# A change to a kernel

A Trainium2 kernel in raw Bass. Each change is traced through the code before it is run; then its result is given, and at the end why.

## The inputs

From the reference program:

~~~python
D_MODEL = 1024
BATCH = 1
SEQ = 1024
DEPTH = 1
CTX_LEN = 256
GRID_W = 64
MIX_W = D_MODEL
GDN_W = MIX_W // 2
SGU_W = MIX_W - GDN_W
HEAD_DIM = 128
GDN_HEADS = GDN_W // HEAD_DIM
SGU_GROUP = 128
SGU_GROUPS = SGU_W // SGU_GROUP
SGU_CHUNK = 128
DELTA_CHUNK = 64
CONV_W = 3
N_EXPERTS = 32
TOP_K = 4
D_FF = D_MODEL
SWIGLU_LIMIT = 7.0
SWIGLU_ALPHA = 1.702
MOE_BLOCK = 128
NORM_EPS = 1e-6
QKV_COLS = 3 * GDN_W
STATE_COLS = QKV_COLS + 4 * GDN_HEADS
Z_END = STATE_COLS + GDN_W
U_END = Z_END + SGU_W
PROJ_COLS = U_END + SGU_W
kernel_name = "hybrid_gdn_sgu_moe_prefix_dit"
_drawn_inputs = setup_inputs
def setup_inputs(seed: int = 0) -> dict:
    key = jax.random.key(seed)
    ks = jax.random.split(key, 24)
    D = D_MODEL
    nrm = lambda k, shape, s: jax.random.normal(k, shape, jnp.float32) * s
    dt = jnp.exp(jax.random.uniform(ks[10], (DEPTH, 2, GDN_HEADS), jnp.float32,
                                    minval=math.log(1e-3), maxval=math.log(1e-1)))
    return {
        "x": nrm(ks[0], (BATCH, SEQ, D), 1.0),
        "c": nrm(ks[1], (BATCH, D), 1.0),
        "ctx": nrm(ks[2], (BATCH, CTX_LEN, D), 1.0),
        "c_ctx": nrm(ks[3], (D,), 1.0),
        "w_ada": nrm(ks[4], (DEPTH, D, 6 * D), D ** -0.5),
        "b_ada": nrm(ks[5], (DEPTH, 6 * D), 0.02),
        "norm_g": 1.0 + nrm(ks[6], (DEPTH, 4, D), 0.05),
        "w_in": nrm(ks[7], (DEPTH, D, PROJ_COLS), D ** -0.5),
        "conv_w": nrm(ks[8], (DEPTH, CONV_W, QKV_COLS), CONV_W ** -0.5),
        "a_log": jnp.log(jax.random.uniform(ks[9], (DEPTH, 2, GDN_HEADS), jnp.float32, minval=1.0, maxval=16.0)),
        "dt_bias": dt + jnp.log(-jnp.expm1(-dt)),
        "gdn_norm_g": 1.0 + nrm(ks[11], (DEPTH, HEAD_DIM), 0.05),
        "sgu_ln_g": 1.0 + nrm(ks[12], (DEPTH, SGU_GROUPS, SGU_GROUP), 0.05),
        "sgu_ln_b": nrm(ks[13], (DEPTH, SGU_GROUPS, SGU_GROUP), 0.02),
        "sgu_w": nrm(ks[14], (DEPTH, SGU_GROUPS, SGU_CHUNK, SGU_CHUNK), SGU_CHUNK ** -0.5),
        "sgu_b": 1.0 + nrm(ks[15], (DEPTH, SGU_GROUPS, SGU_CHUNK), 0.1),
        "w_out": nrm(ks[16], (DEPTH, MIX_W, D), MIX_W ** -0.5),
        "router_w": nrm(ks[17], (DEPTH, D, N_EXPERTS), D ** -0.5),
        "router_b": nrm(ks[18], (DEPTH, N_EXPERTS), 0.01),
        "w_gu": nrm(ks[19], (DEPTH, N_EXPERTS, D, 2 * D_FF), D ** -0.5),
        "b_gu": nrm(ks[20], (DEPTH, N_EXPERTS, 2 * D_FF), 0.02),
        "w_down": nrm(ks[21], (DEPTH, N_EXPERTS, D_FF, D), D_FF ** -0.5),
        "b_down": nrm(ks[22], (DEPTH, N_EXPERTS, D), 0.02),
    }
def setup_inputs(seed=0):
    import zlib
    import numpy as np
    out = dict(_drawn_inputs(seed))
    spreads = {}
    factors = {'sgu_ln_b': 2.713, 'b_gu': 6.06, 'b_down': 8.0}
    for name, (base, spread) in spreads.items():
        noise = np.random.default_rng([zlib.crc32(name.encode()), seed]).standard_normal(out[name].shape)
        drawn = base * np.exp(spread * noise) if base else spread * noise
        out[name] = __import__('jax').numpy.asarray(drawn.astype(out[name].dtype))
    for name, factor in factors.items():
        out[name] = (out[name] * factor).astype(out[name].dtype)
    return out
~~~

## The kernel

This version passes the check below. Parts that the changes do not touch are left out, as marked.

~~~python
import concourse.bass as bass
from concourse import mybir
from concourse.alu_op_type import AluOpType as ALU
from contextlib import ExitStack
F32 = mybir.dt.float32
BF16 = mybir.dt.bfloat16
F16 = mybir.dt.float16
I32 = mybir.dt.int32
U32 = mybir.dt.uint32
ACT = mybir.ActivationFunctionType
AX = mybir.AxisListType
P = 128
D = 1024
KD = D // P
SEQ, CTX = 1024, 256
NT = SEQ // P
NC = CTX // P
NA = NT + NC
TOK = SEQ + CTX
H = 4
DIRS = 2
ROW = 64
NE, TOPK = 32, 4
QKV = 3 * H * P
BA = 4 * H
Z0 = QKV + BA
U0 = Z0 + H * P
V0 = U0 + H * P
NADA = 6 * D // 512
EPS = 1e-6
HUGE = 1e30
LIMIT, ALPHA = 7.0, 1.702
WSCALE = 64.0
LINKS = {False: 6, True: 8}
LEVELS = 7
HOTS = 8
MAXB = SEQ * TOPK // P + NE - 1
SLOT = KD * 512
class Link:
    def __init__(self, eng, sem):
        self.eng, self.sem, self.n, self.base = eng, sem, 0, 0
    def __call__(self, ins):
        ins.then_inc(self.sem, 1)
        self.n += 1
        self.eng.wait_ge(self.sem, self.base + self.n)
    def turn(self, t, per):
        self.start, self.per, self.before = self.n, per, self.base
        self.base = t * per + (self.before + self.start)
        self.n = 0
    def end(self, turns):
        assert self.n == self.per, (self.n, self.per)
        self.base, self.n = self.before + self.start + turns * self.per, 0
class Event:
    def __init__(self, sem, per):
        self.sem, self.per = sem, per
    def ahead(self, eng):
        eng.sem_inc(self.sem, self.per)
    def now(self, eng, s, j):
        eng.wait_ge(self.sem, s * self.per + (self.per + j + 1))
    def before(self, eng, s, j):
        eng.wait_ge(self.sem, s * self.per + (j + 1))
def hybrid_block(nc, x, c, ctx_in, c_ctx, w_ada, b_ada, norm_g, w_in, conv_w, a_log, dt_bias,
# ... lines 63 to 65 left out
    with es:
        def sb(name, shape, dt=F32):
            return es.enter_context(nc.sbuf_tensor(name, shape, dt))
        def sem(name):
            return es.enter_context(nc.semaphore(name))
        W = sb("weights", [P, 6 * SLOT])
        HT = sb("hT", [P, KD * TOK])
        QK = sb("qkv", [P, 3 * H * TOK])
# ... lines 74 to 76 left out
        def slot(i):
            return W[:, i * SLOT:(i + 1) * SLOT]
# ... lines 79 to 96 left out
        ident = sb("ident", [P, P])
# ... lines 98 to 126 left out
        def carve(region, sizes):
            at, parts = 0, []
            for n in sizes:
                parts.append(region[:, at:at + n])
                at += n
            assert at <= region.shape[1], at
            return parts
# ... lines 134 to 181 left out
        x1_d = nc.dram_tensor("x1_scratch", (SEQ, D), F32, kind="Internal").ap()
        xn_d = nc.dram_tensor("xn_scratch", (SEQ, D), F32, kind="Internal").ap()
        y_d = nc.dram_tensor("y_scratch", (64 * P, D), F32, kind="Internal").ap()
        b3_d = nc.dram_tensor("b_gu_parts", (3, NE * 2 * D), BF16, kind="Internal").ap()
# ... lines 186 to 189 left out
        dn = [{n: pieces[2 * i + r] for i, n in enumerate(names)} for r in range(DIRS)]
        gst = sb("gst", [P, DIRS, H])
        bst = sb("bst", [P, DIRS, H])
        gs = sb("gs", [P, DIRS, 12])
        ge = sb("ge", [P, DIRS, 12])
        bg = sb("bg", [P, DIRS, H])
        ps = es.enter_context(nc.psum_tensor("ps", [P, 8, 512], F32))
# ... lines 197 to 227 left out
        s_rt = sem("head_norm_roots")
        s_sg = sem("sgu_products_done")
        s_sgf = sem("sgu_gated")
        s_cin = sem("conv_in_ready")
        s_cout = sem("conv_done")
        s_qkv = sem("qkv_ready")
        s_sq = sem("squares_ready")
        s_ss = sem("head_norms_summed")
        s_nrm = sem("qk_normed")
        s_g = sem("decays_ready")
        s_idle = sem("unread")
        e_st = Event(sem("chunk_staged"), 2)
        e_G = Event(sem("decay_sums_done"), 2)
        e_E = Event(sem("decay_differences_ready"), 2)
        e_D = Event(sem("decay_exponentials_ready"), 2)
        e_K = Event(sem("kk_products_done"), 2)
        e_A = Event(sem("a_ready"), 2)
        e_Q = Event(sem("qk_and_transposes_done"), 2)
        e_KV = Event(sem("keys_values_ready"), 2)
        e_B = Event(sem("level_blocks_ready"), 2 * LEVELS)
        e_qd = Event(sem("decayed_queries_ready"), 2)
        NL = LEVELS - 1
        e_P = Event(sem("level_first_product_done"), 2 * NL)
        e_Pc = Event(sem("level_first_product_copied"), 2 * NL)
        e_TP = Event(sem("level_second_product_done"), 2 * NL)
        e_T = Event(sem("inverse_transpose_ready"), 2 * LEVELS)
        e_X = Event(sem("inverse_turned"), 2 * NL)
        e_Xc = Event(sem("inverse_ready"), 2 * NL)
        e_u = Event(sem("u_and_w_done"), 2)
        e_uc = Event(sem("u_and_w_copied"), 2)
        e_ws = Event(sem("w_state_product_done"), 2)
        e_vn = Event(sem("new_values_ready"), 2)
        e_o = Event(sem("output_and_update_done"), 2)
        e_S = Event(sem("state_ready"), 2)
        s_ogate = sem("deltanet_done")
        s_zero = sem("zeros_ready")
        s_fill = sem("unused_rows_zeroed")
        s_wo = [sem(f"w_out_loaded{i}") for i in range(2)]
# ... lines 266 to 333 left out
        def chunk_of(s, r, out):
            if r == 0:
                return s
            return s * -1 + (NC + NA - 1 if out else NC - 1)
        def deltanet(eng, turn):
            with eng.Fori(0, NC) as s:
                turn(s, False)
            with eng.Fori(NC, NA) as s:
                turn(s, True)
        def spread(cols4):
            return cols4.unsqueeze(2).to_broadcast([P, H, P])
        def bank(r, i):
            return ps[:, 4 * r + i, :].rearrange("p (h q) -> p h q", h=H)
        block = es.enter_context(nc.Block())
        def rowvec(ap, n=P):
            return ap.partition_broadcast(n)
        stream = [w_ada[0, :, i * 512:(i + 1) * 512] for i in range(NADA)]
        stream += [w_in[0, :, o:o + 512] for o in (U0, V0, Z0, 0, 512, 1024)]
        NSTR = len(stream)
        STAGED = [q % 3 for q in range(NADA)] + [0, 3, 0, 3, 3, 3]
        def staged(q):
            a = slot(3 + STAGED[q]) if STAGED[q] < 3 else QK[:, 2 * H * TOK:2 * H * TOK + SLOT]
            return a.rearrange("p (k n) -> p k n", k=KD)
        def loads(q):
            return sum(STAGED[j] == STAGED[q] for j in range(q + 1))
        def chunk(q):
            return [W[:, (2 * (q % 3) + i) * SLOT // 2:(2 * (q % 3) + i + 1) * SLOT // 2].bitcast(F16)
                    .rearrange("p (k n) -> p k n", k=KD) for i in range(2)]
        SPANS = [(CTX, 512), (CTX + 512, 512), (0, CTX)]
        G_U, G_V, G_Z, G_QKV = 1, 9, 17, 25
        NG = G_QKV + 3 * 3 * H
        NQK = 3 * 2 * H
# ... lines 366 to 368 left out
        Y_BANK = [2, 6]
        def store_x1(sp, n):
            sp.wait_ge(s_x1, n + 1)
            sp.dma_start(x1_d[n * P:(n + 1) * P, :], x1[:, n % 2, :]).then_inc(s_x1s[n % 2], 16)
            sp.wait_ge(s_n2, n + 1)
            sp.dma_start(xn_d[n * P:(n + 1) * P, :], xn2[:, n % 2, :]).then_inc(s_n2s[n % 2], 16)
        @block.sync
        def _(sp):
# ... lines 377 to 389 left out
            sp.dma_start(y_d[first * P:, :].rearrange("(b p) d -> p b d", p=P),
                         zero.unsqueeze(1).to_broadcast([P, 64 - first, D])).then_inc(s_fill, 16)
            sp.wait_ge(s_fill, 16)
            sp.wait_ge(s_ogate, 1)
# ... lines 394 to 434 left out
        def _(pool):
# ... lines 436 to 457 left out
            pool.iota(idx_f[:, 0:1], pattern=[[0, 1]], base=0, channel_multiplier=0,
                      allow_small_or_imprecise_dtypes=True).then_inc(s_const, 1)
            pool.dma_start(wba[:], w_in[0, :, QKV:QKV + BA].rearrange("(k p) n -> p k n", p=P)).then_inc(s_x[3], 16)
            for i in range(NA):
                pool.wait_ge(s_hh, i + 1)
                pool.tensor_tensor(hl[:, :, i * P:(i + 1) * P], h32[i % 2], hh[:, :, i * P:(i + 1) * P],
                                   ALU.subtract).then_inc(s_hl, 1)
            for n in range(NT):
                pool.wait_ge(s_var, n + 1)
                link(pool.tensor_scalar(lrs[:], mv[:, :, 1], EPS, None, ALU.add))
                pool.tensor_tensor(lrs[:], lrs[:], mhalf[:, 0:H], ALU.pow).then_inc(s_lrs, 1)
            pool.wait_ge(s_g, 1)
            e_st.ahead(pool)
            e_B.ahead(pool)
            e_qd.ahead(pool)
            def turn(s, out):
                for r in range(DIRS):
                    d, n = dn[r], chunk_of(s, r, out)
                    e_Q.before(pool, s, r)
                    e_KV.before(pool, s, r)
                    pool.sem_inc(s_idle, 1)
                    e_qd.before(pool, s, r)
                    pool.sem_inc(s_idle, 1)
                    pool.tensor_copy(gst[:, r, :], gdec[:, bass.ds(n, 1), 4 * r:4 * r + 4].rearrange("p a h -> p (a h)"))
                    pool.tensor_copy(bst[:, r, :], beta[:, bass.ds(n, 1), 4 * r:4 * r + 4].rearrange("p a h -> p (a h)"))
                    pool.tensor_copy(d["kc"], qkvT[:, H:2 * H, bass.ds(n * P, P)])
                    if out:
                        pool.tensor_copy(d["qc"], qkvT[:, 0:H, bass.ds(n * P, P)])
                    pool.tensor_copy(d["vc"], qkvT[:, 2 * H:3 * H, bass.ds(n * P, P)]).then_inc(e_st.sem, 1)
                for l in range(LEVELS):
                    for r in range(DIRS):
                        d = dn[r]
                        if l == 0:
                            e_A.now(pool, s, r)
                            pool.sem_inc(s_idle, 1)
                        if l >= 3:
                            e_P.now(pool, s, 2 * (l - 3) + r)
                            pool.sem_inc(s_idle, 1)
                        elif l >= 1:
                            e_P.before(pool, s, 2 * (l + LEVELS - 4) + r)
                            pool.sem_inc(s_idle, 1)
                        mask = neg0 if l == 0 else same[:, l - 1, :]
                        dst = d["u"] if l == 0 else d["b%d" % (l % 2)]
                        if l == 0:
                            e_vn.before(pool, s, r)
                            pool.sem_inc(s_idle, 1)
                        m = mask[:] if l == 0 else mask
                        pool.tensor_tensor(dst, d["aT"], m.unsqueeze(1).to_broadcast([P, H, P]),
                                           ALU.mult).then_inc(e_B.sem, 1)
                        if l == 1 and out:
                            e_D.now(pool, s, r)
                            pool.sem_inc(s_idle, 1)
                            e_o.before(pool, s, r)
                            pool.sem_inc(s_idle, 1)
                            pool.tensor_tensor(d["qd"], d["qc"], d["eg"], ALU.mult).then_inc(e_qd.sem, 1)
                        elif l == 1:
                            pool.sem_inc(e_qd.sem, 1)
# ... lines 515 to 552 left out
            def gather(n):
                for k in range(TOPK):
                    rows_of = dest_i[:, n * TOPK + k:n * TOPK + k + 1].bitcast(U32)
                    pool.indirect_dma_start(out=yg[n % len(yg)][:, k, :], out_offset=None, in_=y_d,
                                            in_offset=bass.IndirectOffsetOnAxis(ap=rows_of, axis=0),
                                            bounds_check=64 * P - 1).then_inc(s_yg[n % len(yg)], 16)
            for n in range(len(yg)):
                gather(n)
            for n in range(NT):
# ... lines 562 to 565 left out
                if n % (NT // 2) == 0:
                    pool.wait_ge(s_x1l[n // (NT // 2)], 16 * NT // 2)
                pool.tensor_tensor(x1r[:, n, :], acc[:, n % 2, :], x1r[:, n, :], ALU.add).then_inc(s_fin, 1)
        def meta_wait(eng):
            eng.wait_ge(s_meta, 1)
            return meta[0:1, 128:129]
        @block.scalar
        def _(act):
            link = Link(act, s_act)
            def load_x(i):
                src = ctx_in[0, i * P:(i + 1) * P, :] if i < NC else x[0, (i - NC) * P:(i - NC + 1) * P, :]
                act.dma_start(xs[:, i % 2, :], src).then_inc(s_x[i % 2], 16)
# ... lines 578 to 590 left out
            for s in range(2):
                last = act.activation(cs[:, :, s], cols[:, 80 + 8 * s:88 + 8 * s], ACT.Silu)
                link(last)
            act.activation(csh[:, :, 0:2], cs[:], ACT.Copy).then_inc(s_cs, 1)
            def high_w(q):
                act.wait_ge(s_w[STAGED[q]], 16 * loads(q))
                if q >= 3:
                    act.wait_ge(s_wfree, q - 2)
                act.activation(chunk(q)[0], staged(q), ACT.Copy, scale=WSCALE).then_inc(s_whi, 1)
            def high_h(i):
                act.wait_ge(s_hA, i + 1)
                act.wait_ge(s_hV, i + 1)
                act.activation(hh[:, :, i * P:(i + 1) * P], h32[i % 2], ACT.Copy).then_inc(s_hh, 1)
            high_w(0)
            for q in range(NADA + 2):
                if q < NADA:
                    high_w(q + 1)
                if q < NADA:
                    act.wait_ge(s_ada, q + 1)
                    if q >= 2:
                        act.wait_ge(s_adaT, q - 1)
                    act.activation(modrow[0:4, q % 2, :], ps[0:4, q % 2, :], ACT.Copy).then_inc(s_adar, 1)
                if q == 1:
                    act.wait_ge(s_x[3], 16)
                    act.activation(wbah, wba[:], ACT.Copy, scale=WSCALE).then_inc(s_wb, 1)
                    act.wait_ge(s_colT, 2)
                    link(act.activation(sguT, ps[:, 7, :].rearrange("p (g q) -> p g q", g=H), ACT.Copy))
# ... lines 618 to 642 left out
            def take(g):
                act.wait_ge(s_pj, g + 1)
            take(0)
            act.activation(ba[:], ps[:, 0, 0:NA * BA].rearrange("p (n b) -> p n b", n=NA), ACT.Copy,
                           scale=1.0 / WSCALE).then_inc(s_pjf, 1)
            high_w(NADA + 2)
            for g in range(G_U, G_V):
                take(g)
                ct, half = (g - G_U) // 2, (g - G_U) % 2
                act.activation(uT[:, ct, half * 512:(half + 1) * 512], ps[:, g % 6, :],
                               ACT.Gelu_apprx_tanh, scale=1.0 / WSCALE).then_inc(s_pjf, 1)
            act.wait_ge(s_modA, 3)
            act.activation(beta[:], ba[:, :, 0:8], ACT.Sigmoid)
# ... lines 656 to 671 left out
            for g in range(G_Z, G_QKV):
                take(g)
                act.activation(zs[:, g - G_Z, :], ps[:, g % 6, :], ACT.Silu, scale=1.0 / WSCALE).then_inc(s_pjf, 1)
                if g == G_Z + 2:
                    high_w(NADA + 4)
# ... lines 677 to 692 left out
                    act.sem_inc(s_cin, 1)
                    act.sem_inc(s_pjf, 1)
                if m == 2:
                    high_w(NADA + 5)
                j = m - 1
                if 0 <= j < NG - G_QKV:
                    ct, (t0, n) = j // 3, SPANS[j % 3]
                    act.wait_ge(s_cout, j + 1)
                    act.activation(qkvT[:, ct, t0:t0 + n], conv_out[:, j % 2, 0:n], ACT.Silu).then_inc(s_qkv, 1)
                j = m - 2
                if 0 <= j < NQK:
                    ct, (t0, n) = j // 3, SPANS[j % 3]
                    act.wait_ge(s_qkv, j + 1)
                    if j == 0:
                        act.wait_ge(s_sgf, NT)
                    else:
                        act.wait_ge(s_ss, max(j - 1, 1))
                    act.activation(square[:, j % 2, 0:n], qkvT[:, ct, t0:t0 + n], ACT.Square).then_inc(s_sq, 1)
            for e in (e_D, e_Pc, e_Xc, e_uc):
                e.ahead(act)
            def turn(s, out):
                for r in range(DIRS):
                    d = dn[r]
                    e_E.now(act, s, r)
                    e_A.before(act, s, r)
                    if out:
                        e_qd.before(act, s, r)
                        act.activation(d["eg"], bank(r, 0), ACT.Exp)
                    act.activation(ge[:, r, :], gs[:, r, :], ACT.Exp)
                    act.activation(d["decay"], d["decay"], ACT.Exp).then_inc(e_D.sem, 1)
                for l in range(LEVELS):
                    for r in range(DIRS):
                        d = dn[r]
                        if l >= 1:
                            e_P.now(act, s, 2 * (l - 1) + r)
                            act.activation(d["prod"], bank(r, 0), ACT.Copy).then_inc(e_Pc.sem, 1)
                    for r in range(DIRS):
                        d = dn[r]
                        if l < NL:
                            e_X.now(act, s, 2 * l + r)
                            act.activation(d["t"], bank(r, 2), ACT.Copy).then_inc(e_Xc.sem, 1)
                for r in range(DIRS):
                    d = dn[r]
                    e_u.now(act, s, r)
                    act.activation(d["wT"], bank(r, 1), ACT.Copy)
                    act.activation(d["u"], bank(r, 0), ACT.Copy).then_inc(e_uc.sem, 1)
            deltanet(act, turn)
            act.wait_ge(s_ogate, 1)
            act.wait_ge(s_g1, 1)
            act.activation(g1row, ps[:, 6:8, :].rearrange("p b c -> p (b c)"), ACT.Copy).then_inc(s_g1c, 1)
            def o_roots(n):
                for h in range(H):
                    last = act.activation(junk2[:, 0:P], o_acc[:, n, h * P:(h + 1) * P], ACT.Square,
                                          accum_out=ssq[:, h:h + 1])
                    link(last)
                if n >= 1:
                    act.wait_ge(s_on, n)
                act.activation(rst[:, 0:H], ssq[:, 0:H], ACT.Sqrt, scale=1.0 / P, bias=eps_c[:, 0:1]).then_inc(s_os, 1)
                act.wait_ge(s_os, n + 1)
            def mix(n):
                act.wait_ge(s_oT, n + 1)
                act.activation(mixT[:, n % 2], ps[:, 0, :].rearrange("p (k t) -> p k t", k=H), ACT.Copy).then_inc(s_mx, 1)
            o_roots(0)
            o_roots(1)
            mix(0)
            mix(1)
            for n in range(NT):
                act.wait_ge(s_y, n + 1)
                b = Y_BANK[n % 2]
                link(act.activation(junk2, ps[:, b:b + 2, :].rearrange("p b c -> p (b c)"), ACT.Square,
                                    accum_out=ssq[:, 8:9]))
                act.activation(rst[:, 8:9], ssq[:, 8:9], ACT.Sqrt, scale=1.0 / D, bias=eps_c[:, 0:1]).then_inc(s_yr, 1)
                act.wait_ge(s_yr, n + 1)
                act.wait_ge(s_x1, n + 1)
                link(act.activation(junk2, x1[:, n % 2, :], ACT.Square, accum_out=ssq[:, 9:10]))
                act.activation(rst[:, 9:10], ssq[:, 9:10], ACT.Sqrt, scale=1.0 / D, bias=eps_c[:, 0:1]).then_inc(s_x1r, 1)
                act.wait_ge(s_x1r, n + 1)
                if n + 2 < NT:
# ... lines 771 to 786 left out
            def xT_copy(n):
                act.wait_ge(e_xgT.sem, n + 2)
                act.wait_ge(e_xl.sem, n + 1)
                for k in range(KD):
                    last = act.activation(xT[:, k, :], ps[:, k // 4, (k % 4) * P:(k % 4 + 1) * P], ACT.Identity,
                                          scale=sc2[:, k:k + 1], bias=modc[:, 24 + k, 0:1])
                last.then_inc(e_xa.sem, 1)
                act.wait_ge(e_xa.sem, n + 2)
                act.activation(xh, xT, ACT.Copy).then_inc(e_xh.sem, 1)
            def high(n, j):
                act.wait_ge(e_w[j].sem, n * 16 + 32)
                act.activation(wh[j], stage[j % 3].rearrange("p (k n) -> p k n", k=KD), ACT.Copy,
                               scale=WSCALE).then_inc(e_hi.sem, 1)
            for j in range(6):
                high(0, j)
                if j == 1:
                    xT_copy(0)
            with act.Fori(0, MAXB) as t:
                with act.If(t < nblk):
                    new = act.value_load(meta[0:1, bass.ds(t + 65, 1)], min_val=0, max_val=1)
                    def next_high(j):
                        with act.If(new > 0):
                            e_gu.now(act, t, j) if j < 4 else e_dn.now(act, t, j - 4)
                            high(t + 1, j)
                        with act.Else():
                            act.sem_inc(e_hi.sem, 1)
                    def sigmoid(j):
                        e_g.now(act, t, j)
                        act.activation(sig_n[:, j % 2, :], gate_n[:, j % 2, :], ACT.Sigmoid, scale=ALPHA).then_inc(e_sg.sem, 1)
                    def copy_T(j):
                        e_aT.now(act, t, j)
                        if j == 0:
                            e_dn.before(act, t, 1)
                        act.activation(ah[:, 2 * j:2 * j + 2, :],
                                       ps[:, 4 + 3 * (j % 2), 0:256].rearrange("p (k t) -> p k t", k=2),
                                       ACT.Copy).then_inc(e_aTc.sem, 1)
                    def copy_y(i):
                        e_dn.now(act, t, i)
                        if i == 0:
                            e_ys.before(act, t, 15)
                        act.activation(ysb[:, i * 512:(i + 1) * 512], ps[:, 5 + i, :], ACT.Copy,
                                       scale=1.0 / WSCALE).then_inc(e_yc.sem, 1)
                    def store_y():
                        e_yc.now(act, t, 1)
                        act.dma_start(y_d[bass.ds(t * P, P), :], ysb).then_inc(e_ys.sem, 16)
# ... lines 832 to 850 left out
            act.wait_ge(s_g2, 1)
            act.activation(g2row, ps[:, 0:2, :].rearrange("p b c -> p (b c)"), ACT.Copy).then_inc(s_g2c, 1)
            act.wait_ge(s_gT, 1)
            act.activation(gT[0:NE, :], ps[0:NE, 6:8, :].rearrange("p b c -> p (b c)"), ACT.Copy).then_inc(s_gTc, 1)
# ... lines 855 to 860 left out
        def _(dve):
# ... lines 862 to 877 left out
            def low_w(q):
                dve.wait_ge(s_whi, q + 1)
                dve.scalar_tensor_tensor(chunk(q)[1], staged(q), WSCALE, chunk(q)[0], ALU.mult,
                                         ALU.subtract).then_inc(s_wlo, 1)
# ... lines 882 to 932 left out
            def gate(n):
                dve.wait_ge(s_sg, n + 1)
                tmp = v_norm[:, n % 2, :]
                link(dve.tensor_tensor(tmp, ps[:, 6 + n % 2, :], sgu_bb, ALU.add))
                u = uT[:, :, n * P:(n + 1) * P]
                dve.tensor_tensor(u, u, tmp.rearrange("p (g q) -> p g q", g=H), ALU.mult).then_inc(s_sgf, 1)
# ... lines 939 to 964 left out
            for m in range(NG - G_QKV):
                ct, n = m // 3, SPANS[m % 3][1]
                L = ROW if m % 3 < 2 else CTX
# ... lines 968 to 975 left out
                dve.scalar_tensor_tensor(yo[:, :, 0:L - 1], xi[:, :, 1:L], wc[2], yo[:, :, 0:L - 1],
                                         ALU.mult, ALU.add).then_inc(s_cout, 1)
                if m == 2:
                    low_w(NADA + 5)
# ... lines 980 to 998 left out
            def turn(s, out):
                o_at = [o_acc[:, bass.ds(chunk_of(s, r, out) - NC, 1), :].rearrange("p a (h q) -> p (a h) q", h=H)
                        if out else None for r in range(DIRS)]
                link.turn(s - NC if out else s, LINKS[out])
                for r in range(DIRS):
                    d = dn[r]
                    e_G.now(dve, s, r)
                    small = bank(r, 3)[:, 0, :]
                    e_D.before(dve, s, r)
                    link(dve.tensor_copy(gs[:, r, 0:8], small[:, 0:8]))
                    dve.tensor_tensor(gs[:, r, 8:12], gs[:, r, 4:8], gs[:, r, 0:4], ALU.subtract)
                    for h in range(H):
                        last = dve.scalar_tensor_tensor(d["decay"][:, h, :], bank(r, 0)[:, h, :], gs[:, r, h:h + 1],
                                                        zmask[:, r, :], ALU.subtract, ALU.min)
                    last.then_inc(e_E.sem, 1)
                for r in range(DIRS):
                    d = dn[r]
                    e_K.now(dve, s, r)
                    e_D.now(dve, s, r)
                    e_B.before(dve, s, 2 * NL + r)
                    link(dve.tensor_tensor(d["aT"], bank(r, 2), d["decay"], ALU.mult))
                    dve.tensor_tensor(d["aT"], d["aT"], bank(r, 1), ALU.mult).then_inc(e_A.sem, 1)
                for r in range(DIRS):
                    d = dn[r]
                    e_Q.now(dve, s, r)
                    if out:
                        dve.tensor_tensor(d["attnT"], bank(r, 3), d["decay"], ALU.mult)
                    link(dve.tensor_tensor(bg[:, r, :], bst[:, r, :], ge[:, r, 0:4], ALU.mult))
                    dve.tensor_tensor(d["kbg"], bank(r, 0), spread(bg[:, r, :]), ALU.mult)
                    dve.tensor_tensor(d["kdec"], bank(r, 0), spread(ge[:, r, 8:12]), ALU.mult)
                    dve.tensor_tensor(d["vb"], bank(r, 1), spread(bst[:, r, :]), ALU.mult).then_inc(e_KV.sem, 1)
                for l in range(LEVELS):
                    for r in range(DIRS):
                        d = dn[r]
                        if l == 0:
                            e_B.now(dve, s, r)
                            dve.tensor_tensor(d["tT"], d["u"], ident[:].unsqueeze(1).to_broadcast([P, H, P]),
                                              ALU.add).then_inc(e_T.sem, 1)
                        else:
                            e_TP.now(dve, s, 2 * (l - 1) + r)
                            dve.tensor_tensor(d["tT"], d["tT"], bank(r, 1), ALU.add).then_inc(e_T.sem, 1)
                for r in range(DIRS):
                    d = dn[r]
                    e_uc.now(dve, s, r)
                    e_ws.now(dve, s, r)
                    dve.tensor_tensor(d["vnew"], d["u"], bank(r, 2), ALU.subtract).then_inc(e_vn.sem, 1)
                for r in range(DIRS):
                    d = dn[r]
                    o = o_at[r]
                    e_o.now(dve, s, r)
                    if out:
                        link(dve.tensor_tensor(o, o, bank(r, 0), ALU.add))
                    for h in range(H):
                        last = dve.scalar_tensor_tensor(d["state"][:, h, :], d["state"][:, h, :], ge[:, r, 4 + h:5 + h],
                                                        bank(r, 3)[:, h, :], ALU.mult, ALU.add)
                    last.then_inc(e_S.sem, 1)
                link.end(NA - NC if out else NC)
            deltanet(dve, turn)
            dve.wait_ge(e_S.sem, 2 * NA + 2)
# ... lines 1058 to 1061 left out
            def gate_o(n):
                dve.wait_ge(s_os, n + 1)
                link(dve.reciprocal(rst[:, 4:8], rst[:, 0:H]))
                if n >= 2:
                    dve.wait_ge(s_oT, n - 1)
                for h in range(H):
                    cc = slice(h * P, (h + 1) * P)
                    last = dve.scalar_tensor_tensor(on[:, n % 2, cc], o_acc[:, n, cc], rst[:, 4 + h:5 + h],
                                                    zs[:, n, cc], ALU.mult, ALU.mult)
                last.then_inc(s_on, 1)
            def route(n):
# ... lines 1073 to 1087 left out
                else:
                    dve.tensor_tensor(sofar[:, n, :], sofar[:, n - 1, :], chosen[:, n, :], ALU.add).then_inc(s_ch, 1)
            dve.wait_ge(s_g1c, 1)
            gate_o(0)
            gate_o(1)
            for n in range(NT):
# ... lines 1094 to 1100 left out
                dve.wait_ge(s_xr[n % 2], 16 * (n // 2 + 1))
                dve.tensor_tensor(x1[:, n % 2, :], x1[:, n % 2, :], xr[:, n % 2, :], ALU.add).then_inc(s_x1, 1)
                dve.wait_ge(s_x1r, n + 1)
                link(dve.reciprocal(rst[:, 11:12], rst[:, 9:10]))
# ... lines 1105 to 1189 left out
            def low(n, j):
                dve.wait_ge(e_hi.sem, n * 6 + (7 + j))
                dve.scalar_tensor_tensor(wl[j], stage[j % 3].rearrange("p (k n) -> p k n", k=KD), WSCALE, wh[j],
                                         ALU.mult, ALU.subtract).then_inc(e_lo.sem, 1)
# ... lines 1194 to 1200 left out
                    def next_low(n, j, flag):
                        with dve.If(flag > 0):
                            low(n, j)
                        with dve.Else():
                            dve.sem_inc(e_lo.sem, 1)
# ... lines 1206 to 1218 left out
                    def low_T(j):
                        e_aTc.now(dve, t, j)
                        c = slice(2 * j, 2 * j + 2)
                        dve.tensor_tensor(al[:, c, :], ps[:, 4 + 3 * (j % 2), 0:256].rearrange("p (k t) -> p k t", k=2),
                                          ah[:, c, :], ALU.subtract).then_inc(e_al.sem, 1)
# ... lines 1224 to 1241 left out
            def scale(n):
                dve.wait_ge(s_accr, n + 1)
                b = n % 2
                link2(dve.reciprocal(rst[:, 2 + b:3 + b], rst[:, b:b + 1]))
                dve.scalar_tensor_tensor(acc[:, b, :], acc[:, b, :], rst[:, 2 + b:3 + b], g2row, ALU.mult,
                                         ALU.mult).then_inc(s_scl, 1)
# ... lines 1248 to 1261 left out
        def _(pe):
# ... lines 1263 to 1266 left out
            def ada_cols(q):
                pe.wait_ge(s_adar, q + 1)
                if q >= 2:
                    pe.wait_ge(s_mod, q - 1)
                for a in range(4):
                    last = pe.matmul(ps[:, 2 + q % 2, 2 * a:2 * a + 2], modrow[0:4, q % 2, a * P:(a + 1) * P], pair,
                                     start=True, stop=True)
                last.then_inc(s_adaT, 1)
            def loaded(q):
                pe.wait_ge(s_wlo, q + 1)
# ... lines 1277 to 1309 left out
            def thrice_w(dst, h, l, wh, wl, k):
                pe.matmul(dst, h, wh, start=k == 0, stop=False)
                pe.matmul(dst, h, wl, start=False, stop=False)
                return pe.matmul(dst, l, wh, start=False, stop=k == KD - 1)
# ... lines 1314 to 1318 left out
            def free(g):
                if g >= 6:
                    pe.wait_ge(s_pjf, g - 5)
            def columns(g, q, ct, t0, n, bank=None):
                if bank is None:
                    free(g)
                    bank = g % 6
                (wh, wl), c = chunk(q), slice(ct * P, (ct + 1) * P)
                for k in range(KD):
                    last = thrice_w(ps[:, bank, 0:n], wh[:, k, c], wl[:, k, c], hh[:, k, t0:t0 + n], hl[:, k, t0:t0 + n], k)
                last.then_inc(s_pj, 1)
            def natural(g, q, n):
                free(g)
                (wh, wl), c = chunk(q), slice(CTX + n * P, CTX + (n + 1) * P)
                for k in range(KD):
                    last = thrice_w(ps[:, g % 6, :], hh[:, k, c], hl[:, k, c], wh[:, k, :], wl[:, k, :], k)
                last.then_inc(s_pj, 1)
# ... lines 1336 to 1340 left out
            def spatial(n):
                pe.wait_ge(s_vn, n + 1)
                if n >= 2:
                    pe.wait_ge(s_sgf, n - 1)
                for g in range(H):
                    last = pe.matmul(ps[:, 6 + n % 2, g * P:(g + 1) * P], v_norm[:, n % 2, g * P:(g + 1) * P],
                                     sguT[:, g, :], start=True, stop=True)
                last.then_inc(s_sg, 1)
# ... lines 1349 to 1362 left out
            for m in range(NG - G_QKV):
# ... lines 1364 to 1372 left out
                if 0 <= j < NQK:
# ... lines 1374 to 1377 left out
                    if j >= 3:
                        pe.wait_ge(s_rt, j // 3)
                    pe.matmul(ps[:, 5 + j % 3, 0:n], ones[:], square[:, j % 2, 0:n], start=True, stop=True).then_inc(s_ss, 1)
            for e in (e_G, e_K, e_Q, e_P, e_TP, e_X, e_u, e_ws, e_o):
                e.ahead(pe)
            def heads(out, lhsT, rhs):
                for h in range(H):
                    last = pe.matmul(out[:, h, :], lhsT(h), rhs(h), start=True, stop=True)
                return last
            def turn(s, out):
                for r in range(DIRS):
# ... lines 1389 to 1392 left out
                    pe.matmul(small[:, 0:4], tri[:, r, :], gst[:, r, :], start=True, stop=True)
                    pe.matmul(small[:, 4:8], ones[:], gst[:, r, :], start=True, stop=True).then_inc(e_G.sem, 1)
                for r in range(DIRS):
                    kc = dn[r]["kc"]
                    heads(bank(r, 1), lambda h: bst[:, r, h:h + 1].to_broadcast([P, P]), lambda h: ident[:])
                    heads(bank(r, 2), lambda h: kc[:, h, :], lambda h: kc[:, h, :]).then_inc(e_K.sem, 1)
                for r in range(DIRS):
                    d = dn[r]
                    e_E.now(pe, s, r)
                    e_D.now(pe, s, r)
                    if out:
                        heads(bank(r, 3), lambda h: d["kc"][:, h, :], lambda h: d["qc"][:, h, :])
                    for h in range(H):
                        pe.transpose(bank(r, 0)[:, h, :], d["kc"][:, h, :], ident[:])
                    e_A.now(pe, s, r)
                    for h in range(H):
                        last = pe.transpose(bank(r, 1)[:, h, :], d["vc"][:, h, :], ident[:])
                    last.then_inc(e_Q.sem, 1)
                for l in range(LEVELS):
                    if l >= 1:
                        for r in range(DIRS):
                            d = dn[r]
                            if l == 1:
                                e_KV.now(pe, s, r)
                            e_B.now(pe, s, 2 * l + r)
                            e_Xc.now(pe, s, 2 * (l - 1) + r)
                            b = d["b%d" % (l % 2)]
                            heads(bank(r, 0), lambda h: b[:, h, :], lambda h: d["t"][:, h, :]).then_inc(e_P.sem, 1)
                        for r in range(DIRS):
                            d = dn[r]
                            e_Pc.now(pe, s, 2 * (l - 1) + r)
                            heads(bank(r, 1), lambda h: d["prod"][:, h, :],
                                  lambda h: d["tT"][:, h, :]).then_inc(e_TP.sem, 1)
                    if l < NL:
                        for r in range(DIRS):
                            d = dn[r]
                            e_T.now(pe, s, 2 * l + r)
                            for h in range(H):
                                last = pe.transpose(bank(r, 2)[:, h, :], d["tT"][:, h, :], ident[:])
                            last.then_inc(e_X.sem, 1)
                for r in range(DIRS):
                    d = dn[r]
                    e_T.now(pe, s, 2 * NL + r)
                    heads(bank(r, 1), lambda h: d["kbg"][:, h, :], lambda h: d["tT"][:, h, :])
                    heads(bank(r, 0), lambda h: d["tT"][:, h, :], lambda h: d["vb"][:, h, :]).then_inc(e_u.sem, 1)
                for r in range(DIRS):
                    d = dn[r]
                    e_uc.now(pe, s, r)
                    heads(bank(r, 2), lambda h: d["wT"][:, h, :], lambda h: d["state"][:, h, :]).then_inc(e_ws.sem, 1)
                for r in range(DIRS):
# ... lines 1443 to 1446 left out
                    if out:
                        for h in range(H):
                            pe.matmul(bank(r, 0)[:, h, :], d["qd"][:, h, :], d["state"][:, h, :], start=True, stop=False)
                            pe.matmul(bank(r, 0)[:, h, :], d["attnT"][:, h, :], d["vnew"][:, h, :], start=False, stop=True)
                    heads(bank(r, 3), lambda h: d["kdec"][:, h, :], lambda h: d["vnew"][:, h, :]).then_inc(e_o.sem, 1)
            deltanet(pe, turn)
            def spread_row(banks, v):
                for k in range(KD):
                    last = pe.matmul(ps[:, banks + k // 4, (k % 4) * P:(k % 4 + 1) * P],
                                     gvec[:, v, k:k + 1].to_broadcast([P, P]), ident[:], start=True, stop=True)
                return last
# ... lines 1458 to 1461 left out
            def turn_o(n):
                pe.wait_ge(s_on, n + 1)
                if n >= 1:
                    pe.wait_ge(s_mx, n)
                for h in range(H):
                    last = pe.transpose(ps[:, 0, h * P:(h + 1) * P], on[:, n % 2, h * P:(h + 1) * P], ident[:])
                last.then_inc(s_oT, 1)
            def turn_n2(n):
                pe.wait_ge(s_n2, n + 1)
                if n >= 1:
                    pe.wait_ge(s_h2A, n)
                    pe.wait_ge(s_h2V, n)
                for k in range(KD):
                    last = pe.transpose(ps[:, 4 + k // 4, (k % 4) * P:(k % 4 + 1) * P],
                                        xn2[:, n % 2, k * P:(k + 1) * P], ident[:])
                last.then_inc(s_n2T, 1)
            def router(n):
                pe.wait_ge(s_h2A, n + 1)
                pe.wait_ge(s_h2V, n + 1)
                if n >= 1:
                    pe.wait_ge(s_lg, n)
                for k in range(KD):
                    last = pe.matmul(ps[:, 1, 0:NE], h2T[:, n % 2, k, :], rw[:, k, :], start=k == 0, stop=k == KD - 1)
                last.then_inc(s_rt2, 1)
# ... lines 1486 to 1504 left out
            pe.wait_ge(s_ch, NT)
            pe.matmul(ps[0:NE, 1, 0:1], sofar[:, NT - 1, :], ones[:, 0:1], start=True, stop=True).then_inc(s_cnt, 1)
            pe.wait_ge(s_nb, 1)
            pe.matmul(ps[0:NE, 2, 0:1], tri[0:NE, 0, 0:NE], nbf[:], start=True, stop=True)
            pe.matmul(ps[0:1, 5, 0:1], nbf[:], ones[0:NE, 0:1], start=True, stop=True)
            pe.matmul(ps[:, 3, 0:NE], nbf[:, 0:1].to_broadcast([NE, P]), strict[:], start=True, stop=True).then_inc(s_cnt, 1)
            flat = [a.rearrange("p n e -> p (n e)") for a in (chosen, sofar)]
            pe.matmul(ps[:, 0, 0:NT * NE], tri[:, 0, :], flat[0], start=True, stop=False)
            pe.matmul(ps[:, 0, NE:NT * NE], ones[:], flat[1][:, 0:(NT - 1) * NE], start=False, stop=True).then_inc(s_cnt, 1)
            pe.wait_ge(s_past, 1)
            pe.matmul(ps[0:1, 4, 0:64], ones[0:NE, 0:1], past, start=True, stop=True).then_inc(s_cnt, 1)
            M = NT * TOPK
            for m in range(M):
# ... lines 1518 to 1522 left out
            def turn_x():
                for k in range(KD):
                    last = pe.transpose(ps[:, k // 4, (k % 4) * P:(k % 4 + 1) * P], xg[:, k * P:(k + 1) * P], ident[:])
                last.then_inc(e_xgT.sem, 1)
# ... lines 1527 to 1531 left out
                    def thrice(dst, h, l, j, k, start, stop):
                        pe.matmul(dst, h[:, k, :], wh[j][:, k, :], start=start, stop=False)
                        pe.matmul(dst, h[:, k, :], wl[j][:, k, :], start=False, stop=False)
                        return pe.matmul(dst, l[:, k, :], wh[j][:, k, :], start=False, stop=stop)
                    def gate_up(j):
                        dst = ps[:, 2 + j % 2, :]
                        e_gf.now(pe, t, j - 2) if j >= 2 else e_gf.before(pe, t, j + 2)
                        e_lo.now(pe, t, j)
                        if j == 0:
                            e_xl.now(pe, t, 0)
                            e_b3.now(pe, t, 15)
                        pe.matmul(dst, onesb[0:3, :], bias3[0:3, j * 512:(j + 1) * 512], start=True, stop=False)
                        for k in range(KD):
                            last = thrice(dst, xh, xl, j, k, False, k == KD - 1)
                        last.then_inc(e_gu.sem, 1)
                    def turn_act(j):
                        e_act.now(pe, t, j)
                        e_al.now(pe, t, j - 2) if j >= 2 else e_al.before(pe, t, j + 2)
                        for i in range(2):
                            last = pe.transpose(ps[:, 4 + 3 * (j % 2), i * P:(i + 1) * P],
                                                act_n[:, j, i * P:(i + 1) * P], ident[:])
                        last.then_inc(e_aT.sem, 1)
                    def down(i, j):
                        e_al.now(pe, t, j)
                        for k in (2 * j, 2 * j + 1):
                            last = thrice(ps[:, 5 + i, :], ah, al, 4 + i, k, k == 0, k == KD - 1)
                        return last
# ... lines 1559 to 1599 left out
_INS = ["x", "c", "ctx", "c_ctx", "w_ada", "b_ada", "norm_g", "w_in", "conv_w", "a_log", "dt_bias", "gdn_norm_g",
        "sgu_ln_g", "sgu_ln_b", "sgu_w", "sgu_b", "w_out", "router_w", "router_b", "w_gu", "b_gu", "w_down", "b_down"]
DBG = [None]
def kernel(**inputs):
# ... lines 1604 to 1609 left out
    for name in _INS:
        a = _np.ascontiguousarray(inputs[name])
        arrays[f"in_{name}_dram"] = a
        args.append(nc.dram_tensor(f"in_{name}_dram", a.shape, _mybir.dt.from_np(a.dtype), kind="ExternalInput").ap())
    out = nc.dram_tensor("out_0_dram", (1, 1024, 1024), _mybir.dt.float32, kind="ExternalOutput").ap()
    if DBG[0]:
        hybrid_block(nc, *args, out, dbg=nc.dram_tensor("dbg", DBG[0], _mybir.dt.float32, kind="ExternalOutput").ap())
# ... lines 1617 to 1621 left out
~~~

## The check

Each version is built for the chip and then run in the instruction-level simulator with its race detector on. The run must end, and the outputs must be finite and agree with the reference within bounds. A version can fail by a data race, a semaphore race, a deadlock, NaN or inf, wrong values, a read of memory that it has not written, or a refusal by the build. The simulator fills memory that was never written with NaN and refuses most reads of bytes that still belong to an earlier tile.

## Change 1, to the kernel above

~~~diff
--- before.py
+++ after.py
@@ -31,7 +31,7 @@
 HUGE = 1e30
 LIMIT, ALPHA = 7.0, 1.702
 WSCALE = 64.0
-LINKS = {False: 6, True: 8}
+LINKS = {False: 4, True: 6}
 LEVELS = 7
 HOTS = 8
 MAXB = SEQ * TOPK // P + NE - 1
@@ -244,6 +244,7 @@
         e_A = Event(sem("a_ready"), 2)
         e_Q = Event(sem("qk_and_transposes_done"), 2)
         e_KV = Event(sem("keys_values_ready"), 2)
+        e_KA = Event(sem("keys_values_ready_by_act"), 2)
         e_B = Event(sem("level_blocks_ready"), 2 * LEVELS)
         e_qd = Event(sem("decayed_queries_ready"), 2)
         NL = LEVELS - 1
@@ -475,6 +476,8 @@
                     d, n = dn[r], chunk_of(s, r, out)
                     e_Q.before(pool, s, r)
                     e_KV.before(pool, s, r)
+                    pool.sem_inc(s_idle, 1)
+                    e_KA.before(pool, s, r)
                     pool.sem_inc(s_idle, 1)
                     e_qd.before(pool, s, r)
                     pool.sem_inc(s_idle, 1)
@@ -708,7 +711,7 @@
                     else:
                         act.wait_ge(s_ss, max(j - 1, 1))
                     act.activation(square[:, j % 2, 0:n], qkvT[:, ct, t0:t0 + n], ACT.Square).then_inc(s_sq, 1)
-            for e in (e_D, e_Pc, e_Xc, e_uc):
+            for e in (e_D, e_KA, e_Pc, e_Xc, e_uc):
                 e.ahead(act)
             def turn(s, out):
                 for r in range(DIRS):
@@ -720,6 +723,14 @@
                         act.activation(d["eg"], bank(r, 0), ACT.Exp)
                     act.activation(ge[:, r, :], gs[:, r, :], ACT.Exp)
                     act.activation(d["decay"], d["decay"], ACT.Exp).then_inc(e_D.sem, 1)
+                for r in range(DIRS):
+                    d = dn[r]
+                    e_Q.now(act, s, r)
+                    for h in range(H):
+                        act.activation(d["kbg"][:, h, :], bank(r, 0)[:, h, :], ACT.Copy, scale=bg[:, r, h:h + 1])
+                    for h in range(H):
+                        last = act.activation(d["vb"][:, h, :], bank(r, 1)[:, h, :], ACT.Copy, scale=bst[:, r, h:h + 1])
+                    last.then_inc(e_KA.sem, 1)
                 for l in range(LEVELS):
                     for r in range(DIRS):
                         d = dn[r]
@@ -1016,27 +1027,25 @@
                     e_K.now(dve, s, r)
                     e_D.now(dve, s, r)
                     e_B.before(dve, s, 2 * NL + r)
+                    dve.tensor_tensor(bg[:, r, :], bst[:, r, :], ge[:, r, 0:4], ALU.mult)
                     link(dve.tensor_tensor(d["aT"], bank(r, 2), d["decay"], ALU.mult))
                     dve.tensor_tensor(d["aT"], d["aT"], bank(r, 1), ALU.mult).then_inc(e_A.sem, 1)
+                for r in range(DIRS):
+                    d = dn[r]
+                    e_B.now(dve, s, r)
+                    dve.tensor_tensor(d["tT"], d["u"], ident[:].unsqueeze(1).to_broadcast([P, H, P]),
+                                      ALU.add).then_inc(e_T.sem, 1)
                 for r in range(DIRS):
                     d = dn[r]
                     e_Q.now(dve, s, r)
                     if out:
                         dve.tensor_tensor(d["attnT"], bank(r, 3), d["decay"], ALU.mult)
-                    link(dve.tensor_tensor(bg[:, r, :], bst[:, r, :], ge[:, r, 0:4], ALU.mult))
-                    dve.tensor_tensor(d["kbg"], bank(r, 0), spread(bg[:, r, :]), ALU.mult)
-                    dve.tensor_tensor(d["kdec"], bank(r, 0), spread(ge[:, r, 8:12]), ALU.mult)
-                    dve.tensor_tensor(d["vb"], bank(r, 1), spread(bst[:, r, :]), ALU.mult).then_inc(e_KV.sem, 1)
-                for l in range(LEVELS):
+                    dve.tensor_tensor(d["kdec"], bank(r, 0), spread(ge[:, r, 8:12]), ALU.mult).then_inc(e_KV.sem, 1)
+                for l in range(1, LEVELS):
                     for r in range(DIRS):
                         d = dn[r]
-                        if l == 0:
-                            e_B.now(dve, s, r)
-                            dve.tensor_tensor(d["tT"], d["u"], ident[:].unsqueeze(1).to_broadcast([P, H, P]),
-                                              ALU.add).then_inc(e_T.sem, 1)
-                        else:
-                            e_TP.now(dve, s, 2 * (l - 1) + r)
-                            dve.tensor_tensor(d["tT"], d["tT"], bank(r, 1), ALU.add).then_inc(e_T.sem, 1)
+                        e_TP.now(dve, s, 2 * (l - 1) + r)
+                        dve.tensor_tensor(d["tT"], d["tT"], bank(r, 1), ALU.add).then_inc(e_T.sem, 1)
                 for r in range(DIRS):
                     d = dn[r]
                     e_uc.now(dve, s, r)
@@ -1414,6 +1423,7 @@
                             d = dn[r]
                             if l == 1:
                                 e_KV.now(pe, s, r)
+                                e_KA.now(pe, s, r)
                             e_B.now(pe, s, 2 * l + r)
                             e_Xc.now(pe, s, 2 * (l - 1) + r)
                             b = d["b%d" % (l % 2)]
~~~

### Trace

1. Hunks in order:
- `LINKS` drops from 6/8 to 4/6.
- A new event `e_KA`, on its own semaphore, has two counts per turn.
- Pool waits `e_KA.before` before it restages `gst`, `bst`, `kc`, `qc`, `vc`.
- ACT adds `e_KA` to its `ahead` list.
- ACT gains a block: `e_Q.now`, four copies bank(r,0)→`kbg` scaled by `bg`, four copies bank(r,1)→`vb` scaled by `bst`, then an `e_KA` increment.
- DVE computes `bg` before `aT`, without a link.
- DVE's level-0 `tT` moves ahead of the `e_Q.now` loop.
- DVE loses `kbg` and `vb`; `kdec` now raises `e_KV`; the level loop starts at 1.
- PE also waits `e_KA.now` at l == 1.

2. Link count. A context turn has `link(dve.tensor_copy(gs...` twice and `link(dve.tensor_tensor(d["aT"]...` twice, which makes 4. An output turn adds `link(dve.tensor_tensor(o, o, ...` twice, which makes 6. `assert self.n == self.per` holds. The dropped link guarded the `bg` read by `kbg` on DVE, and that reader has moved to ACT.

3. Values of `e_KA`. `ahead` adds 2. At s=0, `before` waits 1 and 2, already met; `now` waits 3 and 4, met by ACT's two increments. At s=4, `before` waits 9 and 10 and `now` waits 11 and 12. At s=9 (NA=10), `now` waits 21 and 22, and the final count is 22. Only ACT increments this semaphore and each count falls to one r, so no other increment can satisfy a wait.

4. Does `bg` reach ACT in time? DVE writes `bg`, then `aT`, waits on the link, then raises `e_A` on the second `aT`. PE runs `e_A.now(pe, s, r)` before the `vc` transposes and `e_Q`, and ACT waits `e_Q.now`. The Trainium skill's vector page gives DVE a strict FIFO and says the next op does not start until the pipe empties; besides, another DVE op and a semaphore wait lie between `bg` and the `e_A` increment. ACT therefore reads a finished `bg`.

5. Inputs of the earlier `bg`. `ge[:, r, 0:4]` is written by ACT just before the `decay` Exp that raises `e_D`, and DVE waits `e_D.now`. `bst` is staged by pool; PE reads it in the product before the one that raises `e_K`, and DVE waits `e_K.now`. PE's own wait on `e_st` falls in the partly omitted turn, so it is not judged.

6. Overwrites one turn later. DVE's `bg` write at s+1 waits `e_D.now(s+1, r)`, an ACT increment issued after all `kbg` copies of turn s. Pool's `bst` write waits `e_KA.before`, raised by the last `vb` copy, while DVE's own `bst` read precedes `e_A` and hence `e_Q`. `kbg` and `vb` are overwritten by ACT after it passed `e_u.now` of the previous turn, which PE raised after reading both. These hazards are ordered.

7. Early `tT`. `e_B.now(dve, s, r)` waits 15 and 16 at s=0. Pool raises them after `e_A.now` and `e_vn.before`, neither of which needs the later DVE block. The prior readers of `tT` ended at `e_u(s-1)`, and DVE had passed `e_uc.now(s-1)`. PE's level-0 transpose into bank(r,2) waits `e_T`, after DVE read that bank for `aT`. `e_T` still counts r=0, r=1 first, then levels 1 to 6.

8. Could the new waits form a cycle? ACT gives `e_D`, then waits `e_Q`. PE gives `e_Q` from `e_E`, `e_D`, `e_A`. DVE gives `e_A` from `e_K` and `e_D`. ACT then gives `e_KA`, and afterwards waits `e_X`, which needs only `e_T`. PE at l=1 waits `e_KV`, `e_KA`, `e_B`, `e_Xc`; none needs a PE step beyond l=0. Pool's `before` waits look one turn back. No cycle appears.

9. Operands. The scales are `[P, 1]` fp32 columns, PSUM reads by ACT are legal, and the outputs are SBUF. The printed code uses a pointer scale with `ACT.Identity` and immediate scales with `ACT.Copy`. The scalar page allows per-partition pointer operands on ACTIVATE, and the tables page says Copy gets special operand handling without forbidding a pointer scale. A small build risk remains.

10. PE writes against the new ACT reads. PE next writes bank(r,0) in the l=1 `heads`, after `e_KV.now` and `e_KA.now`, so both readers of bank(r,0) are done. Bank(r,1) is written later still, after `e_Pc.now`.

11. Do the two readers of bank(r,0) meet each other? ACT passes `e_Q.now(act, s, r)` and reads it for `kbg`. DVE passes `e_Q.now(dve, s, r)` and reads it for `kdec`. At s=0, r=0 both wait for the same value 3, and `out` is false, so DVE has no `attnT` first. Both begin on bank 0, all four quadrants, after one PE increment. No wait by ACT on `e_KV` and none by DVE on `e_KA` lies between them. For r=1 it is bank 4.

12. Does read against read count? The Trainium skill's PSUM page says that ScalarE and VectorE accessing one bank × quadrant together raise `PSUM_COLLISION`, reads against reads included, with wrong data returned. The old code had a single engine, DVE, consume bank(r,0) here; `eg` and `prod` are separated from DVE's reads by `e_E` and `e_D`, and by `e_P` behind `e_KV`. A detector that only looks for conflicting writes would accept the pair, since the bytes do not change.

13. Weighing. Counts, lifetimes and deadlock all close. The one unordered meeting is ACT's `kbg` reads against DVE's `kdec` read in banks 0 and 4, from the first context turn. The forecast is a PSUM bank conflict reported as a race; the uncertainty is whether the check treats two reads as a conflict.

Verdict before the run: it fails with a data race (chance of passing: 45 in 100).

### Result

The version failed with a data race.

~~~text
PsumBankConflict: PSUM bank conflict (core 0): DVE READ(ps) and the earlier Activation READ(ps) both use PSUM bank 0, partitions 0-31, and nothing orders them: the earlier instruction is Activation instruction #266 and engine DVE is only synchronized with Activation instructions through #262.
Prior Instruction I-1739 : ACT Activation out=[dt.float32@hT_set+8576:[[10240, 128], [1, 128]]] in=[dt.float32@ps_set+384:[[4096, 128], [1, 128]], 0, dt.float32@bg_set+3:[[8, 128], [1, 1]], 0] func=ActivationFunctionType.Copy 
Current Instruction I-3398 : DVE TensorTensor wait:S[qk_and_transposes_done]>=R[DVE_tmp_3333] out=[dt.float32@hT_set+9216:[[10240, 128], [1, 512]]] in=[dt.float32@ps_set:[[4096, 128], [1, 512]], dt.float32@ge_set+8:[[24, 128], [1, 4], [0, 128]]] op=AluOpType.mult  update:S[keys_values_ready]++1
~~~

## Trying a fix

Step 11 found this fault. Activation #266 is the `kbg` copy with `h` = 3 (`ps_set+384`, `bg_set+3`), I-3398 is DVE's `kdec` product, both in bank 0, and DVE is synchronized with Activation only through #262. DVE has to wait for `e_KA` before it reads.

~~~diff
--- before.py
+++ after.py
@@ -1041,4 +1041,5 @@
                     if out:
                         dve.tensor_tensor(d["attnT"], bank(r, 3), d["decay"], ALU.mult)
+                    e_KA.now(dve, s, r)
                     dve.tensor_tensor(d["kdec"], bank(r, 0), spread(ge[:, r, 8:12]), ALU.mult).then_inc(e_KV.sem, 1)
                 for l in range(1, LEVELS):
~~~

`e_KA` rises after the last `vb` copy, so all four `kbg` reads precede `kdec`, for banks 0 and 4. ACT needs only `e_Q` to raise it, and DVE has already given `e_A` and the early `tT`, so no cycle forms. `attnT` reads bank(r, 3) and may stay ahead of the wait. `LINKS` keeps its counts. The remaining risk is a second fault in a left-out line or in the output turns, which the first run never reached. Chance of passing: 88 in 100.

The patched version passed the check.

The run confirms that `e_KA.now` before `kdec` orders the two readers in every turn; the patched version was not run on a chip. It cures the fault with more order than needed: `e_KA` also counts the `vb` copies, which read bank(r,1), so their overlap with `kdec` is lost. The forecast's "ACT needs only `e_Q` to raise it" is too narrow: ACT's queue first passes `e_E.now` and `e_A.before`, and `e_qd.before` in output turns.

## Why change 1 failed

The Trainium skill's PSUM page decides the case: two different engines may not use one bank and quadrant at the same time, reads against reads included, so an order has to exist even where no byte changes. Before the change `kbg` and `kdec` were both DVE reads, and one queue held them apart. On a chip, overlapping reads would raise `PSUM_COLLISION` and can return wrong data, by that page; this was not run.

The trace in hindsight. Step 11 decided it, with step 12 giving the rule, and both hold.

Step 4 argues partly from a misread page. It says that the next op waits for an empty pipe; the vector page adds that this is no visibility fence and that an op that is not held starts earlier, so the conclusion rests on the `e_A` increment, which sits on a later DVE op than the `bg` write. The strict FIFO that step 4 credits to the vector page is stated on the PSUM and TensorE pages.

The counts recompute: links 4 and 6, `e_KA` 3 and 4 at s=0, 21 and 22 at s=9, and `e_B` 15 and 16. The patched version adds a wait and no increment, so they stay.

The passing run settles step 9: the build accepted `ACT.Copy` with a pointer scale, and the values agreed. The first run settled step 12's doubt, since the checker objects to two reads. Step 5 left the `e_st` wait to omitted lines.

To carry over. When part of one engine's PSUM work moves to another engine, list for each bank every read and write between two events; two engines must not use one bank and quadrant without an order between them, whichever events release them, even if both only read.
